# A change to a kernel

A Trainium2 kernel in Tile. Each change is traced through the code before it is run; then its result is given, and at the end why.

## The inputs

From the reference program:

~~~python
D_MODEL = 1024
BATCH = 1
SEQ = 512
DEPTH = 2
HEAD_DIM = 64
N_SB_HEADS = 12
SB_WIDTH = N_SB_HEADS * HEAD_DIM
N_MEM_HEADS = 4
MEM_WIDTH = N_MEM_HEADS * HEAD_DIM
MEM_TOKENS = 256
MIX_WIDTH = SB_WIDTH + MEM_WIDTH
POOL_WINDOWS = (2, 4, 8, 16)
N_POOL_GROUPS = len(POOL_WINDOWS)
POOL_WIDTH = SB_WIDTH
POOL_GROUP = POOL_WIDTH // N_POOL_GROUPS
D_FF = -(-8 * D_MODEL // (3 * 256)) * 256
SB_BLOCK = 128
N_A_LAYERS = DEPTH // 2
N_B_LAYERS = DEPTH - N_A_LAYERS
EPS = 1e-6
kernel_name = "yoco_pool_stickbreak_hybrid"
_drawn_inputs = setup_inputs
def setup_inputs(seed: int = 0) -> dict:
    key = jax.random.key(seed)
    ks = jax.random.split(key, 24)
    f32 = jnp.float32
    out_gain = (2.0 * DEPTH) ** -0.5
    def w(k, shape, fan_in, gain=1.0):
        return jax.random.normal(k, shape, f32) * (gain * fan_in ** -0.5)
    def g(k, shape):
        return 1.0 + 0.05 * jax.random.normal(k, shape, f32)
    na, nb = N_A_LAYERS, N_B_LAYERS
    return {
        "x": jax.random.normal(ks[0], (BATCH, SEQ, D_MODEL), f32),
        "mem": jax.random.normal(ks[1], (BATCH, MEM_TOKENS, D_MODEL), f32),
        "mem_norm": g(ks[2], (D_MODEL,)),
        "a_norm_mix": g(ks[3], (na, D_MODEL)),
        "a_w_in": w(ks[4], (na, D_MODEL, MIX_WIDTH), D_MODEL),
        "a_w_group": w(ks[5], (na, N_POOL_GROUPS, POOL_GROUP, POOL_GROUP), POOL_GROUP),
        "a_scale": g(ks[6], (na, POOL_WIDTH)),
        "a_w_mem_kv": w(ks[7], (na, D_MODEL, 2 * MEM_WIDTH), D_MODEL),
        "a_w_out": w(ks[8], (na, MIX_WIDTH, D_MODEL), MIX_WIDTH, out_gain),
        "a_norm_ffn": g(ks[9], (na, D_MODEL)),
        "a_w_gu": w(ks[10], (na, D_MODEL, 2 * D_FF), D_MODEL),
        "a_w_down": w(ks[11], (na, D_FF, D_MODEL), D_FF, out_gain),
        "kv_norm": g(ks[12], (D_MODEL,)),
        "w_kv": w(ks[13], (D_MODEL, 2 * SB_WIDTH), D_MODEL),
        "b_norm_mix": g(ks[14], (nb, D_MODEL)),
        "b_w_q": w(ks[15], (nb, D_MODEL, MIX_WIDTH), D_MODEL),
        "b_w_mem_kv": w(ks[16], (nb, D_MODEL, 2 * MEM_WIDTH), D_MODEL),
        "b_w_out": w(ks[17], (nb, MIX_WIDTH, D_MODEL), MIX_WIDTH, out_gain),
        "b_norm_ffn": g(ks[18], (nb, D_MODEL)),
        "b_w_gu": w(ks[19], (nb, D_MODEL, 2 * D_FF), D_MODEL),
        "b_w_down": w(ks[20], (nb, D_FF, D_MODEL), D_FF, out_gain),
        "final_norm": g(ks[21], (D_MODEL,)),
    }
def setup_inputs(seed=0):
    import zlib
    import numpy as np
    out = dict(_drawn_inputs(seed))
    spreads = {}
    factors = {'mem_norm': 8.0,
     'a_norm_mix': 3.14,
     'a_scale': 2.838,
     'a_norm_ffn': 2.81,
     'kv_norm': 4.167,
     'b_norm_mix': 8.0,
     'b_norm_ffn': 3.206}
    for name, (base, spread) in spreads.items():
        noise = np.random.default_rng([zlib.crc32(name.encode()), seed]).standard_normal(out[name].shape)
        drawn = base * np.exp(spread * noise) if base else spread * noise
        out[name] = __import__('jax').numpy.asarray(drawn.astype(out[name].dtype))
    for name, factor in factors.items():
        out[name] = (out[name] * factor).astype(out[name].dtype)
    return out
~~~

## The kernel

This version passes the check below.

~~~python
from collections import deque
from contextlib import ExitStack
import numpy as np
import concourse.bass as bass
import concourse.tile as tile
from concourse import mybir
from concourse.masks import make_identity
from concourse._compat import with_exitstack
F32 = mybir.dt.float32
F32R = mybir.dt.float32r
AF = mybir.ActivationFunctionType
ALU = mybir.AluOpType
AX = mybir.AxisListType
PSUM = bass.MemoryType.PSUM
P = 128
S = 512
D = 1024
KD = D // P
M = 256
FF = 2816
NJ = FF // P
PARTS = {
    "a": [((0, 8), [(0, 8)]), ((8, 16), [(8, 16)]), ((16, 22), [(16, 22)])],
    "b": [((0, 8), [(0, 8)]), ((8, 16), [(8, 16)]), ((16, 22), [(16, 18)])],
}
LAST = (18, 22)
EPS = 1e-6
SCALE = 0.125
G_MEM, G_AMIX, G_AFFN, G_KV, G_BMIX, G_BFFN, G_FIN = range(7)
WINDOWS = (2, 4, 8, 16)
IN_GROUPS = [(2, 3, 4, 5), (6, 7, 0, 1)]
OUT_PARTS = {"a": [(3, 4, 5, 0, 1, 2), (6, 7)], "b": [(6, 7, 0, 1, 2), (3, 4, 5)]}
NRAW = 4
SLOTS = {"xs": 16, "hm": 16, "kq": 8, "v": 8, "k2": 12, "hl": 4, "wt": 8, "nb": 3, "at": 4, "ev": 3, "ss": 1, "rb": 3}
TAG_OF = {}
for _tag, _names in {
    "xs": "xh xl",
    "hm": "hh hl mixh mixl memh meml v4_a_mem kb",
    "kq": "y xin qs kda",
    "v": "vs kdb v4_b_mem",
    "k2": "x kh kl ph pl",
    "hl": "hk kf qkf qh ql",
    "wt": "pt be u s pf sg xg",
    "nb": "nb it g1 u1 sq bc o",
    "at": "ath atl sql",
    "ev": "tb om ob memraw",
    "ss": "ssq",
    "rb": "rb ssm",
}.items():
    for _n in _names.split():
        TAG_OF[_n] = _tag
WHOLE = 8
NACC = 4
STAGGER = 2
AHEAD = 2
WARM = 20
M_W, M_T, M_AV, M_EVAC, M_MIX, M_POOL = (1.39, 0.87, 0.42, 0.64, 2.75, 0.44)
T_DMA = 1.9
COST = {
    "act": ("act", 0.12, 8.3e-4),
    "acts": ("act", 0.2, 8.3e-4),
    "exp": ("act", 0.33, 8.3e-4),
    "dve": ("dve", 0.065, 1.04e-3),
    "stt": ("dve", 0.13, 1.04e-3),
    "scan": ("dve", 0.05, 2.1e-3),
    "copy": ("sp", 0.63, 0.0),
}
SPACE = {'mem': 3.69, 'sb': 0.66}
ROOM = {'mem': 5, 'sb': 7}
AT_ROOM = 2
POOL_LEAD = 1.32
MAN_A = True
MAN_B = True
QKV_GROUPS = [[('q', 6), ('q', 7), ('q', 0), ('q', 1)], [('k', 0), ('k', 1), ('v', 0)], [('q', 2), ('q', 3), ('q', 4), ('q', 5)], [('k', 2), ('k', 3), ('v', 1)], [('k', 4), ('k', 5), ('v', 2)]]
def _plan():
    k8 = list(range(KD))
    def ffn(l, g):
        out = []
        for (j0, j1), downs in PARTS[l]:
            for _ in range(j0, j1, 2):
                out.append((f"{l}_gu", k8, [(0, 512, g)]))
            for d0, d1 in downs:
                out += [(f"{l}_down", list(range(d0, d1)), None)] * 2
        if l == "b":
            out.append(("b_last", list(range(*LAST)) * 2, None))
        return out
    def out(l):
        return [(f"{l}_out", list(ks), None) for ks in OUT_PARTS[l] for _ in range(2)]
    plan = []
    for l in "ab":
        plan += [("a_in", k8, [(0, 512, G_AMIX)])]
        plan += [("a_group", list(range(3)), None)] if l == "b" else []
        plan += [(f"{l}_mem", k8, [(0, 512, G_MEM)])]
    plan += [("a_group", list(range(3, 6)), None)]
    plan += out("a")
    plan += ffn("a", G_AFFN)
    for gi, tiles in enumerate(QKV_GROUPS):
        cuts, c = [], 0
        for t, _ in tiles:
            end, g = c + (M if t == "v" else P), G_BMIX if t == "q" else G_KV
            cuts.append((cuts.pop()[0], end, g) if cuts and cuts[-1][2] == g else (c, end, g))
            c = end
        plan.append((f"b_qkv{gi}", k8, cuts))
    plan += out("b")
    plan += ffn("b", G_BFFN)
    return plan
PLAN = _plan()
class Net:
    def __init__(self, ctx, tc, a, out):
        self.ctx, self.tc, self.nc, self.a, self.out = ctx, tc, tc.nc, a, out
        nc = self.nc
        self.const = ctx.enter_context(tc.tile_pool(name="const", bufs=1))
        self.wp = ctx.enter_context(tc.tile_pool(name="wp", bufs=4))
        self.tp = ctx.enter_context(tc.tile_pool(name="tp", bufs=1))
        self.pp = ctx.enter_context(tc.tile_pool(name="pp", bufs=1, space=PSUM))
        self.turn = 0
        self.now = 0.0
        self.when = {}
        self.free = {"act": 0.0, "dve": 0.0, "sp": 0.0}
        self.sides = ()
        self.banks = [0.0] * (8 - NACC)
        self.accs = deque([0.0] * NACC)
        self.gains = self.const.tile([P, 7 * KD + 6], F32, name="gains")
        nc.scalar.dma_start(self.gains, a["gains"])
        self.ident = self.const.tile([P, P], F32, name="ident")
        make_identity(nc, self.ident)
        self.ones = self.const.tile([P, 1], F32, name="ones")
        nc.gpsimd.memset(self.ones, 1.0)
        self.mhalf = self.const.tile([P, 4], F32, name="mhalf")
        nc.gpsimd.memset(self.mhalf, -0.5)
        warm = self.ps("warm")
        for i in range(WARM):
            nc.tensor.transpose(warm[:, (i % 4) * P:(i % 4 + 1) * P], self.ident, self.ident)
        self.feed, self.ahead = self.bricks(), []
        self.xh = [None] * KD
        self.xl = [None] * KD
    def t(self, name, dtype=F32, cols=S):
        tag = TAG_OF[name]
        return self.tp.tile([P, cols], dtype, tag=tag, name=name, bufs=SLOTS[tag])
    def small(self, name, cols):
        return self.tp.tile([P, 4], F32, tag=name, name=name, bufs=4)[:, :cols]
    def ps(self, name, tag="at"):
        return self.pp.tile([P, S], F32, tag=tag, name=name, bufs=NACC if tag == "acc" else 8 - NACC)
    def any_ps(self, name):
        self.turn = (self.turn + 1) % 8
        return self.ps(name, "acc" if self.turn < NACC else "at")
    def gain(self, g, k):
        return self.gains[:, g * KD + k:g * KD + k + 1]
    def ascale(self, n):
        return self.gains[:, 7 * KD + n:7 * KD + n + 1]
    def bricks(self):
        at, chunk = {}, {}
        for name, ks, gains in PLAN:
            w = self.a[name]
            _, _, cb, cols = w.shape
            for k in ks:
                i = at.get(name, 0)
                at[name] = i + 1
                c, b = divmod(i, cb)
                if name == "a_group":
                    c = 1 - c
                if b == 0:
                    t = self.wp.tile([P, cb, cols], F32, tag="wraw", name=f"wr_{name}_{c}", bufs=NRAW)
                    if i == 0 and name == "a_in":
                        for j in range(cb):
                            self.nc.sync.dma_start(t[:, j, :], w[c, :, j, :])
                            if j == 0:
                                self.first()
                    else:
                        self.nc.sync.dma_start(t, w[c])
                    chunk[name] = t
                yield name, self.wsplit(chunk[name][:, b, :], k, gains, name == "b_last")
    def next_brick(self, name):
        while len(self.ahead) <= AHEAD:
            nxt = next(self.feed, None)
            if nxt is None:
                break
            self.ahead.append(nxt)
        got, parts = self.ahead.pop(0)
        assert got == name
        return parts
    def wsplit(self, w, k, gains=None, stays=False):
        nc = self.nc
        cols = w.shape[-1]
        self.chain([("act", cols), ("dve", cols)] if gains is None else [("acts", cols), ("stt", cols)])
        if stays:
            wh, wl = self.t("xh", F32R), self.t("xl", F32R)
        else:
            wh = self.wp.tile([P, cols], F32R, tag="wh", name="wh", bufs=4)
            wl = self.wp.tile([P, cols], F32R, tag="wl", name="wl", bufs=4)
        if gains is None:
            nc.scalar.copy(wh, w)
            nc.vector.tensor_tensor(out=wl, in0=w, in1=wh.bitcast(F32), op=ALU.subtract)
        else:
            for c0, c1, g in gains:
                nc.scalar.activation(wh[:, c0:c1], w[:, c0:c1], AF.Copy, scale=self.gain(g, k))
                nc.vector.scalar_tensor_tensor(
                    out=wl[:, c0:c1], in0=w[:, c0:c1], scalar=self.gain(g, k),
                    in1=wh.bitcast(F32)[:, c0:c1], op0=ALU.mult, op1=ALU.subtract)
        return wh, wl
    def split(self, src, name="sp"):
        cols = src.shape[-1]
        h = self.t(name + "h", F32R, cols)
        lo = self.t(name + "l", F32R, cols)
        self.nc.scalar.copy(h, src)
        self.nc.vector.tensor_tensor(out=lo, in0=src, in1=h.bitcast(F32), op=ALU.subtract)
        return h, lo
    def in_order(self):
        return self.tc.manual_schedule(engines={mybir.EngineType.PE})
    def tick(self, cols):
        self.now += cols / 2400
    def at(self, *key):
        return self.when.get(key, np.inf)
    def load(self, engine, n, after=0.0):
        engine, fixed, each = COST[engine]
        self.free[engine] = max(self.free[engine], self.now, after) + fixed + n * each
        return self.free[engine]
    def chain(self, ops, after=0.0):
        for engine, n in ops:
            after = self.load(engine, n, after)
        return after
    def copies(self, after, n, *key):
        for par in range(2):
            for _ in range(n):
                after = self.load("copy", 0, after)
            self.when[(*key, par)] = after + T_DMA + M_EVAC
    def bank(self):
        i = int(np.argmin(self.banks))
        return i if self.banks[i] <= self.now else None
    def mm3(self, ps, wh, wl, xh, xl, first, last):
        mm = self.nc.tensor.matmul
        self.tick(3 * xh.shape[-1])
        mm(ps, wh, xh, start=first, stop=False)
        mm(ps, wh, xl, start=False, stop=False)
        mm(ps, wl, xh, start=False, stop=last)
    def stat_add(self, st, src, eng):
        nc = self.nc
        first = "acc" not in st
        sq = self.t(("ssq" if src.shape[-1] == S else "ssm") if first else "sq", F32, src.shape[-1])
        nc.scalar.activation(sq, src, AF.Square)
        if first:
            st["acc"] = sq
        else:
            eng.tensor_tensor(out=st["acc"], in0=st["acc"], in1=sq, op=ALU.add)
    def stat_rs(self, st, more=()):
        nc = self.nc
        sums = [st["acc"], *more]
        width = sums[0].shape[-1]
        nt = width // P
        ps = self.ps("ps_ss")
        for i, acc in enumerate(sums):
            for t in range(nt):
                nc.tensor.matmul(ps[:, t:t + 1], acc[:, t * P:(t + 1) * P], self.ones, start=i == 0 and t == 0,
                                 stop=i == len(sums) - 1 and t == nt - 1)
        var = self.small("var", nt)
        nc.vector.tensor_scalar(out=var, in0=ps[:, :nt], scalar1=1.0 / D, scalar2=EPS, op0=ALU.mult, op1=ALU.add)
        rs = self.small("rs", nt)
        nc.gpsimd.tensor_tensor(out=rs, in0=var, in1=self.mhalf[:, :nt], op=ALU.pow)
        bc = self.t("bc", F32, width)
        nc.vector.tensor_copy(bc.rearrange("p (t f) -> p t f", t=nt), rs.unsqueeze(2).broadcast_to([P, nt, P]))
        st["bc"] = bc
        return rs
    def stat_rb(self, st, in_psum=False):
        nc = self.nc
        bc = st["bc"]
        width = bc.shape[-1]
        pb = self.ps("ps_bc")
        for t in range(width // P):
            nc.tensor.transpose(pb[:, t * P:(t + 1) * P], bc[:, t * P:(t + 1) * P], self.ident)
        if in_psum:
            return pb[:, :width]
        rb = self.t("rb", F32, width)
        nc.scalar.copy(rb, pb[:, :width])
        return rb
    def scales(self, rs):
        sp, sn = self.small("sp", 4), self.small("sn", 4)
        self.nc.vector.tensor_scalar(out=sp, in0=rs, scalar1=SCALE, scalar2=None, op0=ALU.mult)
        self.nc.vector.tensor_scalar(out=sn, in0=rs, scalar1=-SCALE, scalar2=None, op0=ALU.mult)
        return sp, sn
    def new_x(self, n, src):
        self.xh[n], self.xl[n] = self.split(src, "x")
    def old_x(self, n, src):
        nc = self.nc
        x = self.t("x" if n < 6 else "y")
        nc.vector.tensor_tensor(out=x, in0=src, in1=self.xh[n].bitcast(F32), op=ALU.add)
        nc.vector.tensor_tensor(out=x, in0=x, in1=self.xl[n].bitcast(F32), op=ALU.add)
        return x
    def gemm(self, name, ks, rhs, nb, alone=False, fine=False):
        ps = [self.any_ps("acc") if alone else self.ps("acc", "acc") for _ in range(nb)]
        for i, k in enumerate(ks):
            xh, xl = rhs(k)
            wh, wl = self.next_brick(name)
            for n in range(nb):
                b = slice(n * P, (n + 1) * P)
                self.mm3(ps[n], wh[:, b], wl[:, b], xh, xl, i == 0, i == len(ks) - 1)
                if fine and n < nb - 1:
                    yield ps
            yield ps
    def product(self, name, ks, nb, mul, evac, alone=False):
        ps = [self.any_ps("acc") if alone else self.ps("acc", "acc") for _ in range(nb)]
        w = {}
        for i, n in staggered(len(ks), nb):
            if i not in w:
                w[i] = self.next_brick(name)
            if i == 0 and not alone:
                self.until(self.accs.popleft())
            mul(ps[n], n, *w[i], ks[i], i == 0, i == len(ks) - 1)
            if i == len(ks) - 1:
                done = evac(n, ps[n])
                if not alone:
                    self.accs.append(done)
            yield
    def times(self, rhs):
        def mul(ps, n, wh, wl, k, first, last):
            b = slice(n * P, (n + 1) * P)
            self.mm3(ps, wh[:, b], wl[:, b], *rhs(k), first, last)
        return mul
    def fill(self):
        while any(next(s, False) for s in self.sides):
            pass
    def until(self, time):
        while time > self.now:
            if not any(next(s, False) for s in self.sides):
                self.now += 0.1
    def wait(self, *key):
        while self.at(*key) > self.now:
            if not any(next(s, False) for s in self.sides):
                self.now += 0.1
    def weave(self, main, *sides):
        self.sides = sides
        for _ in main:
            self.fill()
        self.sides = ()
    def rest(self, g):
        for more in g:
            if not more:
                self.now += 0.1
    def xr(self, k):
        return self.xh[k], self.xl[k]
    def ffn(self, name, gidx, x, st, final=False):
        nc = self.nc
        rb = None
        nst = {}
        hs = {}
        for pi, ((j0, j1), downs) in enumerate(PARTS[name]):
            for j in range(j0, j1, 2):
                for k, ps in enumerate(self.gemm(f"{name}_gu", range(KD), self.xr, 4, True)):
                    if rb is None and k == 3:
                        self.stat_rs(st)
                    if rb is None and k == 6:
                        rb = self.stat_rb(st)
                for i in range(2):
                    g1 = self.t("g1")
                    nc.vector.tensor_tensor(out=g1, in0=ps[2 * i], in1=rb, op=ALU.mult)
                    u1 = self.t("u1")
                    nc.vector.tensor_tensor(out=u1, in0=ps[2 * i + 1], in1=rb, op=ALU.mult)
                    sg = self.t("sg")
                    nc.scalar.activation(sg, g1, AF.Sigmoid)
                    nc.vector.tensor_tensor(out=u1, in0=g1, in1=u1, op=ALU.mult)
                    nc.vector.tensor_tensor(out=u1, in0=u1, in1=sg, op=ALU.mult)
                    hs[j + i] = self.split(u1, "h")
            for d0, d1 in downs:
                end = d1 == NJ
                for ng in range(2):
                    for ps in self.gemm(f"{name}_down", range(d0, d1), lambda k: hs[k], 4, True):
                        pass
                    for i in range(4):
                        n = 4 * ng + i
                        nc.vector.tensor_tensor(out=x[n], in0=ps[i], in1=x[n], op=ALU.add)
                        if end:
                            self.new_x(n, x[n])
                            self.stat_add(nst, x[n], nc.vector)
        if final:
            self.finish(hs, x)
        return nst
    def finish(self, hs, x):
        nc = self.nc
        ks = range(*LAST)
        w = [[self.next_brick("b_last") for _ in ks] for _ in range(2)]
        def scaled(tok, st):
            xg = []
            for n in range(KD):
                if n % 2 == 0:
                    xg.append(self.t("xg").rearrange("p (i t) -> p i t", i=2))
                nc.scalar.activation(xg[-1][:, n % 2, :], x[n][:, tok], AF.Copy, scale=self.gain(G_FIN, n))
            rb = self.stat_rb(st, True)
            for n in range(KD):
                o = xg[n // 2]
                nc.vector.tensor_tensor(out=o[:, n % 2, :], in0=o[:, n % 2, :], in1=rb, op=ALU.mult)
                if n % 2:
                    nc.sync.dma_start(self.out[:, n - 1:n + 1, tok], o)
                    yield
        done = iter(())
        for th in range(2):
            tok = slice(th * M, (th + 1) * M)
            st, tail = {}, []
            for n in range(KD):
                ps = self.any_ps("last")[:, :M]
                b = slice((n % 4) * P, (n % 4 + 1) * P)
                for i, k in enumerate(ks):
                    wh, wl = w[n // 4][i]
                    self.mm3(ps, wh[:, b], wl[:, b], hs[k][0][:, tok], hs[k][1][:, tok], i == 0, i == len(ks) - 1)
                xn = x[n][:, tok]
                nc.vector.tensor_tensor(out=xn, in0=ps, in1=xn, op=ALU.add)
                if n < KD - 3:
                    self.stat_add(st, xn, nc.vector)
                else:
                    sq = self.t("sql", F32, M)
                    nc.scalar.activation(sq, xn, AF.Square)
                    tail.append(sq)
                if n > 1:
                    next(done, None)
            self.stat_rs(st, tail)
            drain(done)
            done = scaled(tok, st)
        drain(done)
    def stack_q(self, src):
        hl = self.split(src, "q")
        out = []
        for par in range(2):
            t = self.t("qs", F32R)
            for i in range(2):
                to = 64 * (i ^ par)
                self.nc.sync.dma_start(t.bitcast(F32)[to:to + 64], hl[i].bitcast(F32)[64 * par:64 * par + 64])
            out.append(t)
        return out
    def dup_k(self, kf):
        nc = self.nc
        hk, kl = self.t("hk", F32R), self.t("kl", F32R)
        nc.scalar.copy(hk, kf)
        nc.vector.tensor_tensor(out=kl, in0=kf, in1=hk.bitcast(F32), op=ALU.subtract)
        out = []
        for par in range(2):
            to = self.t("kh", F32R), self.t("kb", F32R)
            for t, src in zip(to, (hk, kl)):
                self.both_halves(t, src, par)
            out.append(to)
        return out
    def dup_mem_k(self, kf, name):
        nc = self.nc
        hl = self.t("hk", F32R)
        nc.scalar.copy(hl[:, :M], kf)
        nc.vector.tensor_tensor(out=hl[:, M:], in0=kf, in1=hl.bitcast(F32)[:, :M], op=ALU.subtract)
        out = []
        for par in range(2):
            t = self.t("kd" + name, F32R)
            self.both_halves(t, hl, par)
            out.append((t[:, :M], t[:, M:]))
        return out
    def both_halves(self, t, src, par):
        for i in range(2):
            self.nc.sync.dma_start(t.bitcast(F32)[64 * i:64 * i + 64], src.bitcast(F32)[64 * par:64 * par + 64])
    def stack_v(self, ps, nh, rs, name, whole=False):
        nc = self.nc
        if whole:
            v = self.t(name, F32, M).rearrange("p (h d) -> p h d", h=nh)
            nc.scalar.activation(v, ps.rearrange("p (h d) -> p h d", h=nh), AF.Copy, scale=rs)
            return v
        v = self.t(name, F32R)
        v = v.rearrange("p (h d) -> p h d", h=nh)
        src = ps.rearrange("p (h d) -> p h d", h=nh)
        nc.scalar.activation(v[:, :, 0:64], src, AF.Copy, scale=rs)
        nc.vector.scalar_tensor_tensor(
            out=v[:, :, 64:128], in0=src, scalar=rs, in1=v.bitcast(F32)[:, :, 0:64], op0=ALU.mult, op1=ALU.subtract)
        return v
    def transpose_block(self, blocks, q0, whole=False):
        nc = self.nc
        tp = self.ps("tp")
        for i, blk in enumerate(blocks):
            nc.tensor.transpose(tp[:, i * P:(i + 1) * P], blk, self.ident)
        tp = tp[:, :len(blocks) * P]
        if whole:
            t = self.t("ath", F32, len(blocks) * P)
            nc.scalar.copy(t, tp)
            return t,
        return self.split(tp, "at")
    def finish_head(self, av, o, r):
        tb = self.t("tb")
        self.nc.scalar.copy(tb[0:64], av[64:128])
        self.nc.vector.tensor_tensor(out=o[r:r + 64], in0=av[0:64], in1=tb[0:64], op=ALU.add)
    def mem_weights(self, qs, kd, pr, sp, sn):
        nc = self.nc
        kh, kl = kd
        pt = self.t("pt")
        z = self.ps("zm")
        for i in range(2):
            t = 2 * pr + i
            self.tick(2 * M)
            nc.tensor.matmul(z[:, i * M:(i + 1) * M], qs[:, t * P:(t + 1) * P], kh, start=True, stop=False)
            nc.tensor.matmul(z[:, i * M:(i + 1) * M], qs[:, t * P:(t + 1) * P], kl, start=False, stop=True)
        mx = self.small("mx", 2)
        nc.vector.tensor_reduce(out=mx, in_=z.rearrange("p (a m) -> p a m", a=2), axis=AX.X, op=ALU.max)
        nc.vector.tensor_tensor(out=mx, in0=mx, in1=sn[:, 2 * pr:2 * pr + 2], op=ALU.mult)
        sm = self.small("sm", 2)
        for i in range(2):
            b = slice(i * M, (i + 1) * M)
            nc.scalar.activation(pt[:, b], z[:, b], AF.Exp, scale=sp[:, 2 * pr + i:2 * pr + i + 1], bias=mx[:, i:i + 1],
                                 accum_out=sm[:, i:i + 1])
        nc.vector.reciprocal(sm, sm)
        for i in range(2):
            b = slice(i * M, (i + 1) * M)
            nc.scalar.activation(pt[:, b], pt[:, b], AF.Copy, scale=sm[:, i:i + 1])
        read = self.chain([("dve", S), ("dve", 2), ("exp", M), ("exp", M)])
        return pt, read + M_T, self.chain([("dve", 2), ("acts", M), ("acts", M)], read) + M_W
    def sb_weights(self, qs, kd, qb, sp, sn):
        nc = self.nc
        kh, kl = kd
        end = (qb + 1) * P
        d0 = qb * P
        z = self.ps("zs")
        q = qs[:, d0:end]
        self.tick(2 * end)
        nc.tensor.matmul(z[:, :end], q, kh[:, :end], start=True, stop=False)
        nc.tensor.matmul(z[:, :end], q, kl[:, :end], start=False, stop=True)
        be, nb = self.t("be"), self.t("nb")
        nc.scalar.activation(nb[:, :end], z[:, :end], AF.Sigmoid, scale=sn[:, qb:qb + 1])
        nc.scalar.activation(be[:, :end], z[:, :end], AF.Sigmoid, scale=sp[:, qb:qb + 1])
        nc.gpsimd.affine_select(out=nb[:, d0:end], in_=nb[:, d0:end], pattern=[[-1, P]], base=0,
                                channel_multiplier=1, compare_op=ALU.is_gt, fill=1.0)
        nc.gpsimd.affine_select(out=be[:, d0:end], in_=be[:, d0:end], pattern=[[-1, P]], base=0,
                                channel_multiplier=1, compare_op=ALU.is_gt, fill=0.0)
        it = self.t("it")
        nc.vector.tensor_tensor_scan(out=it[:, :end][:, ::-1], data0=nb[:, :end][:, ::-1],
                                     data1=nb[:, :end][:, ::-1], initial=1.0, op0=ALU.mult, op1=ALU.bypass)
        nc.vector.tensor_tensor(out=be[:, :end - 1], in0=be[:, :end - 1], in1=it[:, 1:end], op=ALU.mult)
        read = self.chain([("act", end), ("act", end)])
        return be, read + M_T, self.chain([("scan", end), ("dve", end)], read + 0.4) + M_W
    def heads(self, kind, nh, nu, ready, weights, blocks, v, vready, done, whole=lambda h: False):
        wts, ats, due = {}, {}, {}
        n = nh * nu
        w = t = a = 0
        space = 0.0
        while a < n:
            now, bank = self.now, self.bank()
            ha, ia = divmod(a, nu)
            ht, it = divmod(t, nu)
            hw, iw = divmod(w, nu)
            if a < t and due["t", a] <= now and vready(ha) <= now and (ia or bank is not None):
                parts = ats.pop(a)
                if ia == 0:
                    av, home = self.ps("av"), bank
                    self.banks[home] = np.inf
                cols = slice(S - parts[0].shape[-1], S)
                self.tick((4 if whole(ha) else 2) * parts[0].shape[-1])
                vv = v(ha, ia)
                to = av[:, cols]
                for i, part in enumerate(parts):
                    self.nc.tensor.matmul(to, vv, part, start=ia == 0 and i == 0,
                                          stop=ia == nu - 1 and i == len(parts) - 1)
                a += 1
                if ia == nu - 1:
                    self.banks[home] = self.chain([("act", S), ("dve", S)]) + M_AV
                    done(ha, av)
            elif (t < n and t - a < AT_ROOM and w >= (ht + 1) * nu and due["w", ht * nu + nu - 1] <= now
                  and bank is not None):
                blk = blocks(wts, ht, it)
                self.tick(P * 2 * len(blk))
                ats[t] = self.transpose_block(blk, it, whole(ht))
                cols = P * len(blk)
                due["t", t] = self.banks[bank] = self.chain([("act", cols), ("dve", cols)]) + M_T
                t += 1
            elif w < n and w - t < ROOM[kind] and max(ready(hw), space) <= now and bank is not None:
                space = now + SPACE[kind]
                wts[hw, iw], self.banks[bank], due["w", w] = weights(hw, iw)
                w += 1
            else:
                yield False
                continue
            yield True
def staggered(nk, nb):
    for k in range(nk - STAGGER):
        for n in range(nb):
            yield k, n
    for n in range(nb):
        for k in range(nk - STAGGER, nk):
            yield k, n
def drain(g):
    for _ in g:
        pass
@with_exitstack
def trunk_kernel(ctx: ExitStack, tc: tile.TileContext, a, out):
    nc = tc.nc
    net = Net(ctx, tc, a, out)
    def mem_kv(name, mh, ml, rs, rb, res, tag):
        if tag == "acc":
            for _ in range(2):
                net.until(net.accs.popleft())
        pk = net.ps("acck", tag).rearrange("p (n m) -> p n m", n=2)
        pv = net.ps("accv", tag).rearrange("p (n m) -> p n m", n=2)
        for k in range(KD):
            wh, wl = net.next_brick(name)
            for n in range(2):
                b = slice(n * P, (n + 1) * P)
                net.mm3(pk[:, n, :], wh[:, b], wl[:, b], mh[k], ml[k], k == 0 and n == 0, k == KD - 1 and n == 1)
            yield
            for m in range(2):
                b = slice(m * P, (m + 1) * P)
                net.mm3(pv[:, m, :], mh[k][:, b], ml[k][:, b], wh[:, M:], wl[:, M:], k == 0 and m == 0, k == KD - 1 and m == 1)
            yield
        kd = []
        for n in range(2):
            kf = net.t("kf", F32, M)
            nc.vector.tensor_tensor(out=kf, in0=pk[:, n, :], in1=rb(), op=ALU.mult)
            kd += net.dup_mem_k(kf, name[0])
        v = [net.stack_v(pv[:, m, :], 4, rs()[:, m:m + 1], "v4_" + name) for m in range(2)]
        done = net.chain([("dve", M), ("act", M), ("dve", M)] * 2)
        if tag == "acc":
            net.accs += [done] * 2
        done = net.chain([("act", M), ("dve", M)] * 2)
        for n in range(2):
            net.copies(done, 4, name, n)
        net.when[name, "v"] = done + M_EVAC
        res.append((kd, v))
        yield
    def mem_attn(name, qs, kv, mh, ml, scales):
        kd, v = kv
        o = {}
        def done(h, av):
            if h % 2 == 0:
                o[h // 2] = net.t("om")
            net.finish_head(av, o[h // 2], (h % 2) * 64)
            if h % 2:
                mh[6 + h // 2], ml[6 + h // 2] = net.split(o[h // 2], "mix")
                net.when["mix", name[0], 6 + h // 2] = net.chain([("act", S), ("dve", S)]) + M_MIX
        def blocks(w, h, kb):
            return [w[h, t // 2][:, (t % 2) * M + kb * P:(t % 2) * M + (kb + 1) * P] for t in range(4)]
        return net.heads("mem", 4, 2, lambda h: max(net.at(name, h // 2, h % 2), net.at("q", name[0], 6 + h // 2, h % 2)),
                         lambda h, i: net.mem_weights(qs[h], kd[h], i, *scales()),
                         blocks, lambda h, kb: v[kb][:, h, :], lambda h: net.at(name, "v"), done)
    mh, ml = [None] * KD, [None] * KD
    mix = lambda k: (mh[k], ml[k])
    st, x = {}, [None] * KD
    st = {}
    def out_proj(l, side):
        for pi, ks in enumerate(OUT_PARTS[l]):
            last_part = pi == len(OUT_PARTS[l]) - 1
            for ng in range(2):
                def mul(ps, n, wh, wl, k, first, last):
                    net.wait("mix", l, k)
                    net.times(mix)(ps, n, wh, wl, k, first, last)
                def evac(n, ps):
                    m = 4 * ng + n
                    if pi == 0:
                        x[m] = net.old_x(m, ps)
                    else:
                        nc.vector.tensor_tensor(out=x[m], in0=ps, in1=x[m], op=ALU.add)
                    done = net.chain([("dve", S)] * (1 if pi else 2))
                    if last_part:
                        net.new_x(m, x[m])
                        net.stat_add(st, x[m], nc.gpsimd)
                        net.chain([("act", S), ("dve", S), ("act", S)])
                    return done + M_T
                net.weave(net.product(f"{l}_out", ks, 4, mul, evac), side)
        net.rest(side)
    def load_x(k):
        x = xin.pop(k)
        net.new_x(k, x)
        return net.xr(k), x
    inv = net.const.tile([P, 16], F32, name="inv")
    nc.gpsimd.iota(inv, pattern=[[1, 16]], base=1, channel_multiplier=0, allow_small_or_imprecise_dtypes=True)
    nc.vector.reciprocal(inv, inv)
    rb = None
    ph, pl = [None] * 6, [None] * 6
    qs = [None] * 4
    def evac_u(ps):
        u = net.t("u")
        nc.vector.tensor_tensor(out=u, in0=ps, in1=rb, op=ALU.mult)
        return u
    half = net.const.tile([P, 2], F32, name="half")
    nc.gpsimd.memset(half, 0.5)
    nc.gpsimd.memset(half[64:, 1:], 1.0)
    def pool_tile(n, u):
        pf = net.t("pf")
        sm = None
        rows, ops = {}, []
        for side in range(2):
            rows.setdefault((n * P + side * 64) // 192, []).append(side)
        for g, sides in rows.items():
            w = WINDOWS[g]
            r = slice(min(sides) * 64, (max(sides) + 1) * 64)
            if w == 2:
                nc.gpsimd.memset(pf[r, :1], 0.0)
                nc.vector.tensor_tensor(out=pf[r, 1:], in0=u[r, :S - 1], in1=u[r, 1:], op=ALU.subtract)
                ops += [("dve", S)]
                continue
            sm = sm or net.t("s")
            nc.vector.tensor_tensor_scan(out=sm[r, :w], data0=u[r, :w], data1=u[r, :w], initial=0.0,
                                         op0=ALU.add, op1=ALU.bypass)
            nc.vector.tensor_tensor_scan(out=sm[r, w:], data0=u[r, w:], data1=u[r, :S - w], initial=sm[r, w - 1:w],
                                         op0=ALU.add, op1=ALU.subtract)
            e = w - 1
            nc.vector.scalar_tensor_tensor(out=pf[r, e:], in0=sm[r, e:], scalar=1.0 / w, in1=u[r, e:],
                                           op0=ALU.mult, op1=ALU.subtract)
            nc.vector.tensor_tensor(out=pf[r, :e], in0=sm[r, :e], in1=inv[r, :e], op=ALU.mult)
            nc.vector.tensor_tensor(out=pf[r, :e], in0=pf[r, :e], in1=u[r, :e], op=ALU.subtract)
            ops += [("scan", S), ("dve", S)]
        if 0 in rows:
            by = half[:, n:n + 1]
            ph[n], pl[n] = net.t("ph", F32R), net.t("pl", F32R)
            nc.scalar.activation(ph[n], pf, AF.Copy, scale=by)
            nc.vector.scalar_tensor_tensor(out=pl[n], in0=pf, scalar=by, in1=ph[n].bitcast(F32),
                                           op0=ALU.mult, op1=ALU.subtract)
            ops += [("acts", S), ("stt", S)]
        else:
            ph[n], pl[n] = net.split(pf, "p")
            ops += [("act", S), ("dve", S)]
        net.when["pool", n] = net.chain(ops) + M_POOL
    def mem_q(n, ps):
        qs[2 * n], qs[2 * n + 1] = net.stack_q(ps)
        done = net.chain([("act", S), ("dve", S)])
        net.copies(done, 2, "q", "a", 6 + n)
        return done + M_T
    def group(sg):
        for _ in range(3):
            net.until(net.accs.popleft())
        ps = [net.ps("accg", "acc") for _ in range(3)]
        ins = {0: (0, 1), 1: (0, 1, 2), 2: (1, 2)}
        for i in range(3):
            net.wait("pool", 3 * sg + i)
            wh, wl = net.next_brick("a_group")
            for o in range(3):
                if i in ins[o]:
                    b = slice(o * P, (o + 1) * P)
                    net.mm3(ps[o], wh[:, b], wl[:, b], ph[3 * sg + i], pl[3 * sg + i],
                            i == ins[o][0], i == ins[o][-1])
                if i == ins[o][-1]:
                    n = 3 * sg + o
                    h, lo = net.t("mixh", F32R), net.t("mixl", F32R)
                    nc.scalar.activation(h, ps[o], AF.Copy, scale=net.ascale(n))
                    nc.vector.scalar_tensor_tensor(out=lo, in0=ps[o], scalar=net.ascale(n), in1=h.bitcast(F32),
                                                   op0=ALU.mult, op1=ALU.subtract)
                    mh[n], ml[n] = h, lo
                    done = net.chain([("act", S), ("dve", S)])
                    net.when["mix", "a", n] = done + M_MIX
                    net.accs.append(done + M_T)
                yield
    xs, xin = {}, {}
    def fetch_x(k):
        xin[k] = net.t("xin")
        nc.sync.dma_start(xin[k], a["x"][:, k, :])
    net.first = lambda: fetch_x(0)
    net.ahead.append(next(net.feed))
    def x_at(k):
        if k < 4:
            for i in range(4) if k == 3 else (0,):
                fetch_x(k + 1 + i)
        for i in range(k, KD if k == 4 else k + 1):
            if i not in xs:
                xs[i], xin[i] = load_x(i)
        return xs[k]
    memh, meml = [], []
    mst, kvs = {}, []
    def load_mem(k):
        m2 = net.t("memraw")
        nc.sync.dma_start(m2.rearrange("p (k m) -> p k m", k=2), a["mem"][:, k:k + 2, :])
        h, lo = net.split(m2, "mem")
        for i in range(2):
            b = slice(i * M, (i + 1) * M)
            memh.append(h[:, b])
            meml.append(lo[:, b])
            net.stat_add(mst, m2[:, b], nc.vector)
    def pool_tiles(ns, us):
        for n in ns:
            while n not in us:
                yield False
            while net.free["dve"] > net.now + POOL_LEAD:
                yield False
            pool_tile(n, us[n])
            yield True
    us = {}
    def mul_in(ps, n, wh, wl, k, first, last):
        nonlocal rs, sc, rb
        if n == 0 and k not in seen:
            seen.add(k)
            x_at(k)
        net.times(net.xr)(ps, n, wh, wl, k, first, last)
        if n == 3 and k < KD - STAGGER:
            for i in (k,) if k < 4 else range(4, KD) if k == 4 else ():
                net.stat_add(st, xin.pop(i), nc.vector)
            if k % 2 and k > 1:
                load_mem(k - 3)
            if k == 5:
                rs = net.stat_rs(st)
                sc = net.scales(rs)
        if n == 0 and k == KD - 2:
            rb = net.stat_rb(st)
    def evac_in(n, ps):
        n = IN_GROUPS[box["in"]][n]
        if n < 6:
            us[n] = evac_u(ps)
            return net.load("dve", S) + M_T
        return mem_q(n - 6, ps)
    rs = sc = None
    seen = set()
    box = {"in": 0}
    drain(net.product("a_in", range(KD), 4, mul_in, evac_in, True))
    for k in (4, 6):
        load_mem(k)
    pt = pool_tiles((3, 4, 5, 2, 0, 1), us)
    with net.in_order() if MAN_A else ExitStack():
        for k, _ in enumerate(mem_kv("a_mem", memh, meml, lambda: mrs, lambda: mrb, kvs, "at")):
            if k == 5:
                mrs = net.stat_rs(mst)
            if k == 11:
                mrb = net.stat_rb(mst)
            next(pt, None)
        box["in"] = 1
        net.weave(net.product("a_in", range(KD), 4, net.times(net.xr), evac_in), pt)
        ma = mem_attn("a_mem", qs, kvs[0], mh, ml, lambda: sc)
        net.weave(group(1), pt)
        net.weave(mem_kv("b_mem", memh, meml, lambda: mrs, lambda: mrb, kvs, "acc"), pt)
        net.rest(pt)
        net.weave(group(0), ma)
        st = {}
        out_proj("a", ma)
    st = net.ffn("a", G_AFFN, x, st)
    qst, kst = [None] * 16, [None] * 12
    qm = [None] * 4
    vt = {}
    mh, ml = [None] * KD, [None] * KD
    def qkv(gi):
        tiles = QKV_GROUPS[gi]
        units = [u for u, (t, _) in enumerate(tiles) for _ in range(1 + (t == "v"))]
        first = units.index(len(tiles) - 1)
        def evac(n, ps):
            t, i = tiles[units[n]]
            if t == "v":
                vt.setdefault(i, [])
                for m in range(2):
                    tok = 2 * (n - first) + m
                    vt[i].append(net.stack_v(ps[:, m * M:(m + 1) * M], 4, box["rs"][:, tok:tok + 1], "vs", 4 * i >= WHOLE))
            elif t == "k":
                f = net.t("qkf")
                nc.vector.tensor_tensor(out=f, in0=ps, in1=box["rb"], op=ALU.mult)
                kst[2 * i], kst[2 * i + 1] = net.dup_k(f)
            elif i < 6:
                qst[2 * i], qst[2 * i + 1] = net.stack_q(ps)
            else:
                qm[2 * i - 12], qm[2 * i - 11] = net.stack_q(ps)
            ops = [("act", S), ("dve", S)]
            done = net.chain([("dve", S)] + ops if t == "k" else ops)
            if t == "v":
                net.when[t, "b", i] = done + M_EVAC
            else:
                net.copies(done, 4 if t == "k" else 2, t, "b", i)
            return done + M_T
        def mul(ps, n, wh, wl, k, begins, ends):
            if gi == 0 and n == 0 and k == 5:
                box["rs"] = net.stat_rs(st)
                box["sc"] = net.scales(box["rs"])
            if gi == 0 and n == 0 and k == 7:
                box["rb"] = net.stat_rb(st)
            xh, xl = net.xr(k)
            if tiles[units[n]][0] != "v":
                b = slice(n * P, (n + 1) * P)
                net.mm3(ps, wh[:, b], wl[:, b], xh, xl, begins, ends)
                return
            for m in range(2):
                b = slice((2 * (n - first) + m) * P, (2 * (n - first) + m + 1) * P)
                net.mm3(ps[:, m * M:(m + 1) * M], xh[:, b], xl[:, b], wh[:, first * P:], wl[:, first * P:],
                        begins and m == 0, ends and m == 1)
        return net.product(f"b_qkv{gi}", range(KD), len(units), mul, evac, gi == 0)
    def attention():
        o = {}
        def done(h, av):
            if h >= WHOLE:
                if h % 2 == 0:
                    o[h // 2] = net.t("mixh", F32R), net.t("mixl", F32R)
                r = slice(64 * (h % 2), 64 * (h % 2) + 64)
                hi, lo = o[h // 2]
                nc.scalar.copy(hi[r], av[r])
                nc.vector.tensor_tensor(out=lo[r], in0=av[r], in1=hi.bitcast(F32)[r], op=ALU.subtract)
                if h % 2:
                    mh[h // 2], ml[h // 2] = hi, lo
                    net.when["mix", "b", h // 2] = net.chain([("act", S), ("dve", S)]) + M_MIX
                return
            if h % 2 == 0:
                o[h // 2] = net.t("ob")
            net.finish_head(av, o[h // 2], (h % 2) * 64)
            if h % 2:
                mh[h // 2], ml[h // 2] = net.split(o[h // 2], "mix")
                net.when["mix", "b", h // 2] = net.chain([("act", S), ("dve", S)]) + M_MIX
        def blocks(w, h, kb):
            return [w[h, qb][:, kb * P:(kb + 1) * P] for qb in range(kb, 4)]
        return net.heads("sb", 12, 4, lambda h: max(net.at("q", "b", h // 2, h % 2), net.at("k", "b", h // 2, h % 2)),
                         lambda h, i: net.sb_weights(qst[h], kst[h], i, *box["sc"]), blocks,
                         lambda h, kb: vt[h // 4][kb][:, (h % 4) // 2 * 2:(h % 4) // 2 * 2 + 2, :] if h >= WHOLE
                         else vt[h // 4][kb][:, h % 4, :], lambda h: net.at("v", "b", h // 4), done, lambda h: h >= WHOLE)
    att = attention()
    ma = mem_attn("b_mem", qm, kvs[1], mh, ml, lambda: box["sc"])
    with net.in_order() if MAN_B else ExitStack():
        for gi in range(len(QKV_GROUPS)):
            net.weave(qkv(gi), ma, att)
        net.rest(ma)
        st = {}
        out_proj("b", att)
    net.ffn("b", G_BFFN, x, st, final=True)
def _feature_major(x):
    x = np.asarray(x)[0]
    return np.ascontiguousarray(x.T.reshape(-1, P, x.shape[0]).transpose(1, 0, 2))
def _chunks(bricks, cb=2):
    b = np.stack(bricks)
    n, p, c = b.shape
    return np.ascontiguousarray(b.reshape(n // cb, cb, p, c).transpose(0, 2, 1, 3))
def _rows(w, k):
    return w[k * P:(k + 1) * P]
def _by_k(w, cols, ks=None):
    ks = range(w.shape[0] // P) if ks is None else ks
    return [_rows(w, k)[:, cols] for k in ks]
def kernel(**inputs):
    import concourse.bacc as bacc
    from concourse.bass_utils import run_bass_kernel_spmd
    w = {k: np.asarray(v) for k, v in inputs.items()}
    arr = {"x": _feature_major(w["x"]), "mem": _feature_major(w["mem"])}
    gains = [w["mem_norm"], w["a_norm_mix"][0], w["a_norm_ffn"][0], w["kv_norm"], w["b_norm_mix"][0],
             w["b_norm_ffn"][0], w["final_norm"], w["a_scale"][0]]
    arr["gains"] = np.ascontiguousarray(np.concatenate([g.reshape(-1, P).T for g in gains], axis=1))
    halves = [slice(0, 512), slice(512, 1024)]
    cols = [np.concatenate([np.arange(n * P, (n + 1) * P) for n in ns]) for ns in IN_GROUPS]
    arr["a_in"] = _chunks([b for c in cols for b in _by_k(w["a_w_in"][0], c)])
    for l in "ab":
        arr[f"{l}_out"] = _chunks([b for ks in OUT_PARTS[l] for c in halves for b in _by_k(w[f"{l}_w_out"][0], c, ks)])
    for l in "ab":
        arr[f"{l}_mem"] = _chunks(_by_k(w[f"{l}_w_mem_kv"][0], slice(0, 512)))
        gu, dn = w[f"{l}_w_gu"][0], w[f"{l}_w_down"][0]
        bl = []
        for j in range(0, NJ, 2):
            cols = np.concatenate([np.arange(c, c + P) for c in (j * P, FF + j * P, (j + 1) * P, FF + (j + 1) * P)])
            bl += _by_k(gu, cols)
        arr[f"{l}_gu"] = _chunks(bl)
        bl = []
        for _, downs in PARTS[l]:
            for d0, d1 in downs:
                for c in halves:
                    bl += _by_k(dn, c, range(d0, d1))
        arr[f"{l}_down"] = _chunks(bl)
        if l == "b":
            arr["b_last"] = _chunks([b for c in halves for b in _by_k(dn, c, range(*LAST))])
    grp = np.zeros((2, 3 * P, 3 * P), w["a_w_group"].dtype)
    for g in range(4):
        b = slice((g % 2) * 192, (g % 2 + 1) * 192)
        grp[g // 2, b, b] = w["a_w_group"][0, g]
    arr["a_group"] = _chunks([grp[g, i * P:(i + 1) * P] for g in (0, 1) for i in range(3)], 3)
    cut = {"q": lambda n: w["b_w_q"][0][:, n * P:(n + 1) * P], "k": lambda n: w["w_kv"][:, n * P:(n + 1) * P],
           "v": lambda n: w["w_kv"][:, 768 + n * M:768 + (n + 1) * M]}
    for gi, tiles in enumerate(QKV_GROUPS):
        arr[f"b_qkv{gi}"] = _chunks(_by_k(np.concatenate([cut[t](n) for t, n in tiles], axis=1), slice(None)))
    nc = bacc.Bacc("TRN2", target_bir_lowering=False, num_devices=1)
    aps = {}
    feed = {}
    for k, v in arr.items():
        feed[f"in_{k}_dram"] = v
        aps[k] = nc.dram_tensor(f"in_{k}_dram", v.shape, mybir.dt.from_np(v.dtype), kind="ExternalInput").ap()
    out = nc.dram_tensor("out_0_dram", (P, KD, S), F32, kind="ExternalOutput").ap()
    with tile.TileContext(nc, schedule_with_timeline_sim=True) as tc:
        trunk_kernel(tc, aps, out)
    r = run_bass_kernel_spmd(nc, [feed], core_ids=[0])
    y = r.results[0]["out_0_dram"]
    return np.ascontiguousarray(y.transpose(1, 0, 2).reshape(D, S).T)[None]
~~~

## The check

Each version is built for the chip and then run in the instruction-level simulator with its race detector on. The run must end, and the outputs must be finite and agree with the reference within bounds. A version can fail by a data race, a semaphore race, a deadlock, NaN or inf, wrong values, a read of memory that it has not written, or a refusal by the build. The simulator fills memory that was never written with NaN and refuses most reads of bytes that still belong to an earlier tile. Tile gives a tile its slot at its first write; tiles of one tag take their slots in the order in which the code first writes them, while other ready work may be reordered; a deadlock over slots is found when the kernel is built. The race detector takes semaphore waits and drains, with what follows from them, as order. Queue order serves between TensorE's matmuls and transposes, except in the row-tile case below; on another engine it does not order a compute instruction's write after an earlier compute instruction's read, whatever the distance. It also counts as data races, when nothing orders them, two engines on one PSUM bank and 32-partition quadrant, reads included; two matmuls from different row tiles of one tiling mode into one bank and quadrant; and two Pool instructions in which different Q7 cores both read or both write the same 16 partitions, the cores being counted from each operand's start partition. A wait on an engine's compute instruction covers its earlier compute instructions. Most reads of SBUF or PSUM bytes last written under another tensor's name are refused, padding included.

## Change 1, to the kernel above

~~~diff
--- before.py
+++ after.py
@@ -31,15 +31,15 @@
 IN_GROUPS = [(2, 3, 4, 5), (6, 7, 0, 1)]
 OUT_PARTS = {"a": [(3, 4, 5, 0, 1, 2), (6, 7)], "b": [(6, 7, 0, 1, 2), (3, 4, 5)]}
 NRAW = 4
-SLOTS = {"xs": 16, "hm": 16, "kq": 8, "v": 8, "k2": 12, "hl": 4, "wt": 8, "nb": 3, "at": 4, "ev": 3, "ss": 1, "rb": 3}
+SLOTS = {"xs": 16, "hm": 16, "kq": 10, "v": 8, "k2": 12, "hl": 2, "wt": 8, "nb": 3, "at": 4, "ev": 3, "ss": 1, "rb": 3}
 TAG_OF = {}
 for _tag, _names in {
     "xs": "xh xl",
     "hm": "hh hl mixh mixl memh meml v4_a_mem kb",
     "kq": "y xin qs kda",
     "v": "vs kdb v4_b_mem",
-    "k2": "x kh kl ph pl",
-    "hl": "hk kf qkf qh ql",
+    "k2": "x kh ph pl",
+    "hl": "kf qkf",
     "wt": "pt be u s pf sg xg",
     "nb": "nb it g1 u1 sq bc o",
     "at": "ath atl sql",
@@ -414,42 +414,40 @@
             drain(done)
             done = scaled(tok, st)
         drain(done)
-    def stack_q(self, src):
-        hl = self.split(src, "q")
+    def stack_q(self, src, *key):
         out = []
         for par in range(2):
             t = self.t("qs", F32R)
-            for i in range(2):
-                to = 64 * (i ^ par)
-                self.nc.sync.dma_start(t.bitcast(F32)[to:to + 64], hl[i].bitcast(F32)[64 * par:64 * par + 64])
+            own, other = slice(64 * par, 64 * par + 64), slice(64 - 64 * par, 128 - 64 * par)
+            self.nc.scalar.copy(t[own], src[own])
+            self.nc.vector.tensor_tensor(out=t[other], in0=src[own], in1=t.bitcast(F32)[own], op=ALU.subtract)
             out.append(t)
-        return out
+            done = self.chain([("act", S), ("dve", S)])
+            self.when[(*key, par)] = done + M_EVAC
+        return out, done
+    def own_half(self, hi, lo, src, par):
+        own, other = slice(64 * par, 64 * par + 64), slice(64 - 64 * par, 128 - 64 * par)
+        self.nc.scalar.copy(hi[own], src[own])
+        self.nc.vector.tensor_tensor(out=lo[own], in0=src[own], in1=hi.bitcast(F32)[own], op=ALU.subtract)
+        return own, other
     def dup_k(self, kf):
-        nc = self.nc
-        hk, kl = self.t("hk", F32R), self.t("kl", F32R)
-        nc.scalar.copy(hk, kf)
-        nc.vector.tensor_tensor(out=kl, in0=kf, in1=hk.bitcast(F32), op=ALU.subtract)
         out = []
         for par in range(2):
             to = self.t("kh", F32R), self.t("kb", F32R)
-            for t, src in zip(to, (hk, kl)):
-                self.both_halves(t, src, par)
+            own, other = self.own_half(*to, kf, par)
+            for t in to:
+                self.nc.sync.dma_start(t.bitcast(F32)[other], t.bitcast(F32)[own])
             out.append(to)
         return out
     def dup_mem_k(self, kf, name):
-        nc = self.nc
-        hl = self.t("hk", F32R)
-        nc.scalar.copy(hl[:, :M], kf)
-        nc.vector.tensor_tensor(out=hl[:, M:], in0=kf, in1=hl.bitcast(F32)[:, :M], op=ALU.subtract)
         out = []
         for par in range(2):
             t = self.t("kd" + name, F32R)
-            self.both_halves(t, hl, par)
-            out.append((t[:, :M], t[:, M:]))
+            to = t[:, :M], t[:, M:]
+            own, other = self.own_half(*to, kf, par)
+            self.nc.sync.dma_start(t.bitcast(F32)[other], t.bitcast(F32)[own])
+            out.append(to)
         return out
-    def both_halves(self, t, src, par):
-        for i in range(2):
-            self.nc.sync.dma_start(t.bitcast(F32)[64 * i:64 * i + 64], src.bitcast(F32)[64 * par:64 * par + 64])
     def stack_v(self, ps, nh, rs, name, whole=False):
         nc = self.nc
         if whole:
@@ -603,12 +601,12 @@
             nc.vector.tensor_tensor(out=kf, in0=pk[:, n, :], in1=rb(), op=ALU.mult)
             kd += net.dup_mem_k(kf, name[0])
         v = [net.stack_v(pv[:, m, :], 4, rs()[:, m:m + 1], "v4_" + name) for m in range(2)]
-        done = net.chain([("dve", M), ("act", M), ("dve", M)] * 2)
+        done = net.chain(([("dve", M)] + [("act", M), ("dve", M)] * 2) * 2)
         if tag == "acc":
             net.accs += [done] * 2
         done = net.chain([("act", M), ("dve", M)] * 2)
         for n in range(2):
-            net.copies(done, 4, name, n)
+            net.copies(done, 1, name, n)
         net.when[name, "v"] = done + M_EVAC
         res.append((kd, v))
         yield
@@ -706,9 +704,7 @@
             ops += [("act", S), ("dve", S)]
         net.when["pool", n] = net.chain(ops) + M_POOL
     def mem_q(n, ps):
-        qs[2 * n], qs[2 * n + 1] = net.stack_q(ps)
-        done = net.chain([("act", S), ("dve", S)])
-        net.copies(done, 2, "q", "a", 6 + n)
+        (qs[2 * n], qs[2 * n + 1]), done = net.stack_q(ps, "q", "a", 6 + n)
         return done + M_T
     def group(sg):
         for _ in range(3):
@@ -833,16 +829,19 @@
                 f = net.t("qkf")
                 nc.vector.tensor_tensor(out=f, in0=ps, in1=box["rb"], op=ALU.mult)
                 kst[2 * i], kst[2 * i + 1] = net.dup_k(f)
-            elif i < 6:
-                qst[2 * i], qst[2 * i + 1] = net.stack_q(ps)
             else:
-                qm[2 * i - 12], qm[2 * i - 11] = net.stack_q(ps)
+                pair, done = net.stack_q(ps, t, "b", i)
+                if i < 6:
+                    qst[2 * i], qst[2 * i + 1] = pair
+                else:
+                    qm[2 * i - 12], qm[2 * i - 11] = pair
+                return done + M_T
             ops = [("act", S), ("dve", S)]
-            done = net.chain([("dve", S)] + ops if t == "k" else ops)
+            done = net.chain([("dve", S)] + 2 * ops if t == "k" else ops)
             if t == "v":
                 net.when[t, "b", i] = done + M_EVAC
             else:
-                net.copies(done, 4 if t == "k" else 2, t, "b", i)
+                net.copies(done, 2, t, "b", i)
             return done + M_T
         def mul(ps, n, wh, wl, k, begins, ends):
             if gi == 0 and n == 0 and k == 5:
~~~

### Trace

1. The hunks, in order.
- `SLOTS`: "kq" 8→10, "hl" 4→2. `kl` leaves "k2"; `hk qh ql` leave "hl".
- `stack_q`: the split and four DMAs go. ScalarE writes `t[own]` from PSUM `src[own]`; VectorE writes `t[other]` from `src[own]` and `t[own]`. It now sets `self.when`.
- `own_half`, `dup_k`, `dup_mem_k`: hi and lo are written on the own 64 partitions, then one SBUF→SBUF DMA per tile fills the other half. `both_halves` is removed.
- `mem_kv`, `mem_q`, `qkv.evac`: cost-model chains and `copies` counts change, which moves the issue order inside the `in_order()` regions.

2. Names and space. `self.t` is now called with `qs`, `kh`, `kb`, `kda`, `kdb`, `kf` and `qkf`, all in `TAG_OF`. No call with `hk`, `kl` or `split(src, "q")` is left. "kq" gains 2×2048 B and "hl" loses 2×2048 B per partition, both sized by 512-column fp32 tiles (`qkf` for "hl"). The net change is 0 B.

3. Values of `stack_q`. Old layout: `to = 64 * (i ^ par)`, so par 0 put hi on 0–63 and lo on 64–127, and par 1 put hi on 64–127 and lo on 0–63. New: par 0 has own 0:64, other 64:128; par 1 has own 64:128, other `slice(0, 64)`. Hi sits on own and lo on other, the same layout. The value is `src[own] - t[own]`, head `par`'s residual. All 128 partitions × 512 columns are written under the name `qs` before the score matmul reads `qs[:, d0:end]`.

4. Is the shifted VectorE write legal? `in0` is PSUM, `in1` is SBUF, both starting at partition 64·par; the output starts at the other half. One tensor input comes from PSUM, which is the limit. The Trainium skill, "VectorE: DVE Perf Modes", says the compiler back end compares the start partitions of the SBUF inputs of `tensor_tensor`, and that the hang needs two SBUF inputs in different quadrants. Here there is one SBUF input. Its model of held instructions tracks the output's start quadrant separately from the inputs', so differing starts are a case it describes. A 64-partition VectorE write to the opposite half is also what `finish_head` does for `r = 64`, from inputs at `[0:64]`; the case of inputs at 64 and output at 0 is new. The slices go through dim 0 only. In `own_half`, `src[own]`, `hi[own]` and `lo[own]` all start at the same partition.

5. Two engines on one PSUM bank and quadrant? Sequence on `ps`: ACT(par 0, partitions 0–63), DVE(par 0, 0–63), ACT(par 1, 64–127), DVE(par 1, 64–127). Each DVE op reads `t.bitcast(F32)[own]`, which the ACT copy of the same par wrote, so it waits for that copy. ACT(par 1) and DVE(par 0) are in quadrants 2–3 against 0–1, and DVE(par 1) with ACT(par 0) is covered by the wait on the later ACT instruction. The check counts only the same bank and quadrant. The next matmul into the bank follows the tile's release, which depends on all four readers.

6. The in-tile DMA. `dma_start(t.bitcast(F32)[other], t.bitcast(F32)[own])` reads and writes disjoint partitions, fp32 on both sides, so no cast is asked of the sync queue. In `dup_k`, `kh[own]` comes from ACT and `kb[own]` from DVE, each before its own DMA. In `dup_mem_k`, `t[:, :M][own]` and `t[:, M:][own]` cover 512 columns, so the DMA's source is fully written. The DVE read of `kh[own]` and the DMA read of it are both reads. The removed DMAs carried the waits matmul-after-DMA and DMA-after-split; Tile derives the new ones from the same tiles' accesses.

7. `when` keys. `mem_q` sets ("q","a",6+n,par) and `evac` sets ("q","b",i,par), the keys `net.at` reads. In `qkv.evac`, `t` is the string "q" at the call. The early `return done + M_T` skips `copies` for q. `ready` is still gated on k or memory-k keys, set after `kst` and `kd` exist; for "a_mem", `sc` exists by then.

8. "hl" with 2 slots: can it deadlock? `kf` in `mem_kv`: n=0 and n=1 take both slots. Each is written by DVE from `pk`, read by two ACT copies and two DVE subtractions, then free. Release needs the slots of the destinations: `kda` in "kq", `kdb` in "v", `kh` in "k2", `kb` in "hm". A group holds two `qkf`, for example ('k',0),('k',1). A third `qkf` waits until the first's readers have their destinations. Before the change each k tile used `qkf` plus `hk` from 4 slots, and q splits shared them, so the depth in k tiles was also two.

9. "k2", 12 slots. Layer b holds `x[0..5]` through attention, leaving 6 slots until `old_x` in `out_proj("b")`. Now 12 `kh` tiles rotate through them with no `kl`. Group 1 gives heads 0–3, group 3 heads 4–7, group 4 heads 8–11. After group 3, 8 `kh` have been asked for, so heads 0 and 1 must have their score matmuls issued on PE earlier. That need existed before, with `kl` adding one more slot. `evac` of k issues no PE work itself; it holds an "acc" bank, which stalls the next group's matmuls. `att` is woven into groups 2 and 3, and q is now ready sooner by `T_DMA` and the copy time.

10. "kq", 10 slots. `y` holds 2. Group 0 writes 8 `qs` (4 memory heads, heads 0–3): 10 in all, which fits exactly. Earlier the staging through `qh`/`ql` freed the bank before the `qs` slot was needed; now the bank is held until both `qs` slots exist, which explains the growth. Group 2 asks for 8 more. By then memory heads and heads 0–3 must release. Do their matmuls sit ahead on PE of what needs the bank? Group 3's matmuls need the banks of group 2's q tiles. The first four `qs` reuse the memory-head slots, whose attention is first in `fill` from group 1 on. The last four reuse heads 0–3, whose 16 score units must be issued before group 3 claims banks three and four of that rotation. `self.accs` does not model slot waits, so this rests on the modelled clock. Each group lasts about 8×4×3×512/2400 ≈ 20 µs plus woven work; `SPACE['sb']` is 0.66 µs per unit and `ROOM` 7 throttles by the transposes. Sixteen units from the end of group 1's k tiles through group 2 and into group 3 is plausible, but the exact order cannot be run by hand.

11. Layer a: `xin` up to 5–8 live early, then 4 `kda`, 4 `qs`, 2 `y`: 10, with two more slots than the former 8.

12. Weighing. No value fault, illegal operand or unwritten read was found. The open risk is a slot cycle on "kq" or "k2" under the fixed PE order (step 10), possible but not shown; next is a refusal of the shifted write. The riskiest new access is `tensor_tensor(out=t[other], in0=src[own], ...)` on the bank ScalarE also reads, closed by `in1=t.bitcast(F32)[own]`. The forecast is a pass.

Verdict before the run: it passes the check (chance of passing: 66 in 100).

### Result

The version passed the check.

## Why change 1 passed

A near version deadlocked:

~~~text
DeadlockException: Deadlock detected!
Tile wh_5508 (needed by I-5510, InstActivation from kernel.py::196) is waiting for a slot of tag 'wh' (without tag= or offset=, a tile's tag is its name) of pool 'wp' (bufs=4); all of that tag's slots are held by wh_5269, wh_5276, wh_5377, wh_5452.
Tile qs_5368 (needed by I-5369, InstTensorCopy from kernel.py::422) is waiting for a slot of tag 'kq' of pool 'tp' (bufs=8); all of that tag's slots are held by qs_4560, qs_5283, qs_5286, qs_5327, qs_5330, qs_5353, qs_5356, qs_5365.
[cut]
~~~

From that version to this one (the hunks that bear on the fault; 3 others are left out):

~~~diff
--- before.py
+++ after.py
@@ -32,5 +32,5 @@
 OUT_PARTS = {"a": [(3, 4, 5, 0, 1, 2), (6, 7)], "b": [(6, 7, 0, 1, 2), (3, 4, 5)]}
 NRAW = 4
-SLOTS = {"xs": 16, "hm": 16, "kq": 8, "v": 8, "k2": 12, "hl": 4, "wt": 8, "nb": 3, "at": 4, "ev": 3, "ss": 1, "rb": 3}
+SLOTS = {"xs": 16, "hm": 16, "kq": 10, "v": 8, "k2": 12, "hl": 2, "wt": 8, "nb": 3, "at": 4, "ev": 3, "ss": 1, "rb": 3}
 TAG_OF = {}
 for _tag, _names in {
@@ -841,9 +838,9 @@
                 return done + M_T
             ops = [("act", S), ("dve", S)]
-            done = net.chain([("dve", S)] + ops if t == "k" else ops)
+            done = net.chain([("dve", S)] + 2 * ops if t == "k" else ops)
             if t == "v":
                 net.when[t, "b", i] = done + M_EVAC
             else:
-                net.copies(done, 4, t, "b", i)
+                net.copies(done, 2, t, "b", i)
             return done + M_T
         def mul(ps, n, wh, wl, k, begins, ends):
~~~

The weakest place is tag "kq" in layer b. The new `stack_q` writes `qs` straight from PSUM, so an "acc" bank stays held until both `qs` tiles have a slot, while `net.in_order()` fixes TensorE's order. The rule comes from the check and the code: a tile gets its slot at its first write, and a `qs` slot returns only after that head's score matmuls.

Group 0 of `QKV_GROUPS` writes 8 `qs` and group 2 writes 8 more. `y` holds nothing then, since `old_x` makes it anew in `out_proj("b")`. With 8 slots the sixteenth tile needs all 8 earlier ones released.

The message fits this. `qs_5368` waits, and the holders are seven tiles from `qs_5283` to `qs_5365` plus the older `qs_4560`, likely one of group 0's last heads. Its score matmuls likely stand behind a group 3 matmul that needs the held bank. `wh_5508` likely waits behind the same stall.

`"kq": 10` keeps it right: only 6 of the 8 must be released. The `evac` hunk also shifts when k is marked ready; either edit alone is not run. The original kernel lived with 8 slots because the split into `qh`/`ql` freed the bank and only DMAs waited for `qs`. The pass settles nothing about the shifted `t[other]` write on the chip.

The trace in hindsight. Step 10 named the deciding risk but miscounted it and left it open.

Step 9: "Layer b holds `x[0..5]` through attention, leaving 6 slots" is false. Their last readers are in `ffn("a")`, so 12 `kh` have 12 slots until `old_x`, and "heads 0 and 1 must" release early does not follow.

Step 10: "`y` holds 2 … fits exactly" is false: 8 of 10 are used. "The last four reuse heads 0–3" is false: two tiles take free slots, and six releases suffice, not eight.

Step 10's "plausible" order was a guess; step 4 leaned on `finish_head`. The result settles that no slot cycle forms and that the build accepts the shifted write.

To carry over. When a staging tile is removed so that a PSUM bank is evacuated straight into a long-lived tile under a fixed TensorE order, count that tag's live tiles from their real last readers. Then check how many must be released before the matmul that next needs the bank.
